# A change to a kernel

A Trainium2 kernel in raw Bass. Each change is traced through the code before it is run; then its result is given, and at the end why.

## The inputs

From the reference program:

~~~python
D_MODEL = 1024
BATCH = 1
SEQ = 512
DEPTH = 2
DEC_BATCH = 8
DEC_SEQ = 8
PAST_LEN = 2048
PAGE_SIZE = 128
N_A = DEPTH // 2
N_B = DEPTH - N_A
MEM_W = D_MODEL // 4
H_MEM = 4
MEM_HD = MEM_W // H_MEM
N_MEM = 256
RET_HD = 128
H_RET = (D_MODEL - MEM_W) // RET_HD
RET_W = H_RET * RET_HD
RET_CHUNK = 128
V_HD = 128
H_MLA = (D_MODEL - MEM_W) // V_HD
MLA_W = H_MLA * V_HD
Q_LORA = 384
KV_LORA = 256
NOPE = 128
ROPE = 64
Q_BLOCK = 128
D_FF = 4 * D_MODEL
ROPE_BASE = 10000.0
EPS = 1e-6
kernel_name = 'yoco_retention_mla_memory_decoder_step'
F32 = jnp.float32
~~~

The reference program's inputs, by name, type and shape:

~~~text
x_prompt: float32 [1, 512, 1024]
x_sample: float32 [8, 8, 1024]
mem_prompt: float32 [1, 256, 1024]
state_ret: float32 [1, 8, 6, 128, 128]
cache_mla: float32 [160, 128, 320]
cache_mem_k: float32 [2, 8, 256, 4, 64]
cache_mem_v: float32 [2, 8, 256, 4, 64]
page_table: int32 [8, 16]
a_norm1: float32 [1, 1024]
a_w_in: float32 [1, 1024, 3328]
a_w_out: float32 [1, 1024, 1024]
b_norm1: float32 [1, 1024]
b_w_in: float32 [1, 1024, 640]
b_q_norm: float32 [1, 384]
b_w_qb: float32 [1, 384, 1152]
b_w_out: float32 [1, 1024, 1024]
kv_norm: float32 [1024]
w_dkv: float32 [1024, 320]
kv_a_norm: float32 [256]
w_uk: float32 [6, 256, 128]
w_uv: float32 [6, 256, 128]
mem_norm: float32 [2, 1024]
w_mem_k: float32 [2, 1024, 256]
w_mem_v: float32 [2, 1024, 256]
mlp_norm: float32 [2, 1024]
w_up: float32 [2, 1024, 4096]
w_down: float32 [2, 4096, 1024]
final_norm: float32 [1024]
~~~

## The kernel

This version passes the check below. Parts that the changes do not touch are left out, as marked.

~~~python
from contextlib import ExitStack
import numpy as np
import concourse.bass as bass
from concourse import mybir
F32 = mybir.dt.float32
F32R = mybir.dt.float32r
I32 = mybir.dt.int32
ALU = mybir.AluOpType
ACT = mybir.ActivationFunctionType
AX = mybir.AxisListType.X
P = 128
D = 1024
KD = D // P
SEQ, NB, TS = 512, 8, 8
# ... lines 15 to 20 stand in the diff
H_RET, RET_W = 6, 768
H_MLA, Q_LORA, KV, NOPE, ROPE = 6, 384, 256, 128, 64
CKR = KV + ROPE
D_FF = 4096
PAST, PAGE = 2048, 128
NPAGES = PAST // PAGE
EPS = 1e-6
MLA_SCALE = float(NOPE + ROPE) ** -0.5
MEM_SCALE = float(MEM_HD) ** -0.5
# ... lines 30 to 39 left out
GROUP = 8
NGROUP = D_FF // (GROUP * P)
NEW = NS
CHUNK = 512
# ... lines 44 to 48 left out
M_MLP = [0, 0]
M_OUT[0] = M_Z + 2 + 4 * H_RET
M_MLP[0] = M_OUT[0] + KD
M_KV = M_MLP[0] + 2 * GROUP * NGROUP
# ... lines 53 to 56 left out
M_END = M_MLP[1] + 2 * GROUP * NGROUP
QB = [0, 6, 1, 2, 7, 3, 8, 4, 5]
NRAW = 4
NSPLIT = 2
LAP = 2 * GROUP
# ... lines 62 to 65 left out
ACTS = KD * TILE
A_RES = BASE
A_XH = A_RES + ACTS
A_XL = A_XH + ACTS
A_MH = A_XL + ACTS
A_ML = A_MH + ACTS
A_RAW = A_ML + ACTS
A_WH = A_RAW + NRAW * KD * P * 4
A_WL = A_WH + NSPLIT * KD * P * 4
A_KT = A_WL + NSPLIT * KD * P * 4
A_MROW = A_KT + DEPTH * 2 * NMEM * 4
A_IDENT = A_MROW + DEPTH * 2 * 512 * 4
A_ONES = A_IDENT + 512
A_GAIN = A_ONES + 512
A_VEC = A_GAIN + 288
A_RSTD = A_VEC + 256
A_SS = A_RSTD + TILE
# ... lines 83 to 97 left out
def freed(n):
    return n - plain(max(0, min(n, M_OUT[1]) - M_QB))
# ... lines 100 to 103 left out
class Count:
    def __init__(self, sem):
        self.sem, self.n, self.lap, self.i, self.at = sem, 0, 0, None, 0
    def enter(self, i, lap):
        self.i, self.lap, self.at = i, lap, self.n
    def leave(self, laps):
        assert self.n - self.at == self.lap, (self.n - self.at, self.lap)
        self.n, self.i = self.at + laps * self.lap, None
    def value(self):
        return self.n if self.i is None else self.i * self.lap + self.n
def at(pos, i, lap=LAP):
    return pos if i is None else i * lap + pos
def halves(ap):
    return ap.rearrange("p (a b) -> p a b", a=2)
def build(nc, t, o):
    with ExitStack() as ctx:
        def sb(name, shape, dtype, where):
            size = int(np.prod(shape[1:])) * 4
            assert where >= BASE and where % 32 == 0 and where + size <= SB_END, (name, where, size)
            return nc.alloc_sbuf_tensor_at(name, shape, dtype, offset=where)
        def sem(name):
            return ctx.enter_context(nc.semaphore(name))
        res = sb("res", [P, KD, ROWS], F32, A_RES)
        xh = sb("xh", [P, KD, ROWS], F32R, A_XH)
# ... lines 128 to 133 stand in the diff
        kT = sb("kT", [P, DEPTH, 2, NMEM], F32, A_KT)
        mrow = sb("mrow", [P, DEPTH, 2, 2 * MEM_W], F32, A_MROW)
        ident = sb("ident", [P, P], F32, A_IDENT)
        ones = sb("ones", [P, P], F32, A_ONES)
        gain = sb("gain", [P, N_GAIN], F32, A_GAIN)
        rstd = sb("rstd", [P, ROWS], F32, A_RSTD)
        ss = sb("ss", [P, ROWS], F32, A_SS)
        sq = sb("sq", [P, ROWS], F32, A_SQ)
        t1 = sb("t1", [P, ROWS], F32, A_T1)
# ... lines 143 to 152 left out
        take = area(A_MH)
# ... lines 154 to 203 left out
        for layer in range(DEPTH):
            tk = area((A_XH, b0)[layer])
# ... lines 206 to 223 left out
        qn = sb("qn", [P, H_MLA, ROWS], F32, A_MH)
        ukT = sb("ukT", [P, H_MLA, KV], F32, A_ML)
        uk = sb("uk", [P, 2, H_MLA, NOPE], F32, A_ML + H_MLA * KV * 4)
        qa = sb("qa", [P, 3, ROWS], F32, A_XH + 3 * TILE)
        uv = sb("uv", [P, 2, H_MLA, P], F32, A_XH + 12288)
        uvs = sb("uvs", [P, 2, H_MLA, P], F32, A_XH)
        CH = 8 * CKR * 4
        page_at = [(w, w + CH // 2) for w in (A_XL + 3 * TILE, A_RAW, A_RAW + CH, A_RAW + 2 * CH)] + [(crow_at, A_RSTD + 8192)]
        pages = [[sb(f"pages{n}_{bb}", [P, 4, CKR], F32, page_at[n][bb]) for bb in range(2)] for n in range(5)]
        cTs = [sb(f"cTs{n}", [P, 20, P], F32, A_XH + n * CH) for n in range(2)]
        mE = sb("mE", [P, 2, CHUNK], F32, A_XH + 2 * CH)
        mPT = sb("mPT", [P, 2, CHUNK], F32, A_RSTD)
        sE = sb("sE", [P, 2, CHUNK], F32, A_RSTD + 4096)
        ols = sb("ols", [P, 2, H_MLA, NS], F32, A_MROW + 4096)
        sPT = sb("sPT", [P, 2, 4, P], F32, A_MROW)
        sA = sb("sA", [P, KV], F32, A_KT)
        table = sb("table", [1, NB * NPAGES], I32, A_XL + 17152)
        sO = sb("sO", [P, KV], F32, A_KT + 1024)
        ytmp = sb("ytmp", [P, KD, ROWS], F32, A_XH)
        yrow = [sb(f"yrow{n}", [P, D], F32, A_MH + n * D * 4) for n in range(RT + 1)]
        vec = sb("vec", [P, 64], F32, A_VEC)
# ... lines 245 to 250 stand in the diff
        w_loaded = [sem(f"w_loaded{s}") for s in range(NRAW)]
        whi_ready, wlo_ready = sem("whi_ready"), sem("wlo_ready")
        acc_ready, acc_free, q_free = sem("acc_ready"), sem("acc_free"), sem("q_free")
        dve_own, act_own = sem("dve_own"), sem("act_own")
        xT_ready = sem("xT_ready")
        res_act = sem("res_act")
        memT_ready, memT_taken = sem("memT_ready"), sem("memT_taken")
# ... lines 258 to 264 stand in the diff
        out_dma, y_out = sem("out_dma"), sem("y_out")
        gate_tanh = sem("gate_tanh")
        me_half, me_sc, me_max, me_exp, me_norm = sem("me_half"), sem("me_sc"), sem("me_max"), sem("me_exp"), sem("me_norm")
        me_tr, me_pt, me_pv, me_hi, me_lo = sem("me_tr"), sem("me_pt"), sem("me_pv"), sem("me_hi"), sem("me_lo")
        ms_kc = [sem(f"ms_kc{n}") for n in range(4)]
        ms_vc = [sem(f"ms_vc{n}") for n in range(4)]
        ms_q, ms_tr, ms_kT = sem("ms_q"), sem("ms_tr"), sem("ms_kT")
        ms_sc, ms_max, ms_exp, ms_ptr, ms_pt, ms_pv, ms_o, ms_otr, ms_hi, ms_lo = (
            sem(f"ms_{n}") for n in ("sc", "max", "exp", "ptr", "pt", "pv", "o", "otr", "hi", "lo"))
# ... lines 274 to 277 left out
        r_var, r_std, r_norm, r_back, r_mix, r_hi, r_lo = (
            sem(f"r_{n}") for n in ("var", "std", "norm", "back", "mix", "hi", "lo"))
# ... lines 280 to 285 left out
        u_half, u_sc, u_max, u_exp, u_norm, u_tr, u_pt, u_pv, u_hi, u_lo = (
            sem(f"u_{n}") for n in ("half", "sc", "max", "exp", "norm", "tr", "pt", "pv", "hi", "lo"))
# ... lines 288 to 293 left out
        left_ready, y_res, y_sq, y_ss, y_out_act = sem("left_ready"), sem("y_res"), sem("y_sq"), sem("y_ss"), sem("y_out_act")
# ... lines 295 to 322 left out
        def _(sp):
            def load(m, src, i=None, k=KD):
                if m >= NRAW or i is not None:
                    sp.wait_ge(wlo_ready, at(m - NRAW + 1, i))
                sp.dma_start(raw[:, m % NRAW, 0:k, :], src).then_inc(w_loaded[m % NRAW], 16)
            for dst, name in ((ident, "c_ident"), (gain, "gains"), (ones, "c_ones")):
# ... lines 329 to 340 left out
            def out_and_mlp(layer, w_out):
                for j in range(KD):
                    load(M_OUT[layer] + j, wcols(w_out, P * j))
                m0 = M_MLP[layer]
# ... lines 345 to 354 left out
            sp.wait_ge(wlo_ready, m - NRAW + 1)
# ... lines 356 to 360 left out
            sp.wait_ge(acc_ready, M_KV + 3)
# ... lines 362 to 372 left out
            for n, j in enumerate(QB):
# ... lines 374 to 377 left out
                sp.wait_ge(wlo_ready, m - NRAW + 1)
# ... lines 379 to 382 left out
            sp.wait_ge(acc_ready, M_OUT[1])
            sp.wait_ge(wlo_ready, M_OUT[1])
# ... lines 385 to 409 left out
        def _(pool):
# ... lines 411 to 434 left out
            pool.wait_ge(x_hi, KD - 2)
# ... lines 436 to 442 left out
            def memory_rows():
                pool.wait_ge(kv_rows, 8)
# ... lines 445 to 473 left out
        def _(pe):
            mm = pe.matmul
            def dense(m, hi, lo, n=HALF, i=None, ready=None, k=None, part=None, half=None, final=None):
                k = k or k_tiles(m)
                part = part or range(k)
                final = k - 1 if final is None else final
                if 0 in part and half != 1:
                    pe.wait_ge(wlo_ready, at(m + 1, i))
                    n_qb = m - 2 - M_QB
                    if i is None and 0 <= n_qb < len(QB) and QB[n_qb] < H_MLA:
                        pe.wait_ge(q_free, plain(n_qb + 1))
                    elif m >= 2 or i is not None:
                        pe.wait_ge(acc_free, at(freed(m - 1), i))
                s = m % NSPLIT
                cols = ((0, 0),) if n != HALF else ((0, 0), (1, HALF)) if half is None else ((half, HALF * half),)
                for kk in part:
                    if ready is not None:
                        pe.wait_ge(ready[0], ready[1](kk))
                    for nth, (w, x) in enumerate(((wh, hi), (wh, lo), (wl, hi))):
                        for c, col in cols:
                            last = mm(ps[:, 2 * (m % 2) + c, 0:n], w[:, s, kk, :], x(kk, col, n),
# ... lines 495 to 506 stand in the diff
                    pe.transpose(ps[:, bank, 0:P], ident[:, :], ident[:, :])
            def x_turn(kk):
                b = X_BANK[kk]
                if kk in X_AFTER:
                    pe.wait_ge(x_lo, X_AFTER[kk] + 1)
                for r in range(RT + 1):
                    if kk == 0:
                        pe.wait_ge(x_in[r], 16)
# ... lines 515 to 519 left out
            def query_step(j, kk):
                if j and kk == 0:
                    pe.wait_ge(x_lo, 3)
                dense(M_Q + j, tiles(xh), tiles(xl), ready=(x_lo, lambda kk: kk + 1), part=range(kk, kk + 1))
            def row_scales():
                pe.wait_ge(diag_ready, 1)
                pe.wait_ge(gain_in, 16 * 3)
                pe.wait_ge(x_lo, 7)
                for r in range(RT):
                    mm(ps[:, 6, P * r:P * r + P], ones[:, :], t1[:, P * r:P * r + P], start=True, stop=True)
                mm(ps[:, 7, 0:NS], ones[0:NS, :], t1[0:NS, SEQ:ROWS], start=True, stop=True).then_inc(ss_ps, 1)
            def memory_turn(n):
                if n == 0:
                    pe.wait_ge(mem_in, 16 * 2)
                    pe.wait_ge(x_lo, KD)
# ... lines 535 to 541 left out
            def memory_scales():
                pe.wait_ge(diag_ready, 2)
                pe.wait_ge(memT_taken, 1)
                for r in range(2):
                    last = mm(ps[:, 4, P * r:P * r + P], ones[:, :], rmem[:, P * r:P * r + P], start=True, stop=True)
                last.then_inc(ss_ps, 1)
            def memory_tile(j):
                layer = j // 4
                dense(M_MEM + j, lambda kk, col, n: mh[:, kk, NMEM * layer:NMEM * layer + n],
                      lambda kk, col, n: ml[:, kk, NMEM * layer:NMEM * layer + n], n=NMEM,
                      ready=(mem_lo, lambda kk: KD * layer + kk + 1))
            def kv_to_rows(m):
                pe.wait_ge(acc_free, M_MEM + m + 1)
                if m >= 2:
                    pe.wait_ge(kv_rows, m - 1)
# ... lines 557 to 562 left out
            def unit_scores_a(u):
                i, b = u // 2, u % 2
                pe.wait_ge(*((me_lo, u) if u else (ms_lo, 2)))
                mm(ps[:, 7, 0:256], qm[0:64, b, P * i:P * i + P], kT[0:64, 0, b, :], start=True, stop=True).then_inc(me_half, 1)
            def unit_half_a(u):
                i, b = u // 2, u % 2
                pe.wait_ge(me_half, u + 1)
                mm(ps[:, 7, 256:512], qm[64:P, b, P * i:P * i + P], kT[64:P, 0, b, :], start=True, stop=True).then_inc(me_sc, 1)
# ... lines 571 to 576 left out
            def unit_values_a(u):
                pe.wait_ge(me_pt, u + 1)
# ... lines 579 to 584 left out
            def sample_keys(layer, b):
# ... lines 586 to 592 left out
                else:
                    pe.wait_ge(std_ready, 6)
# ... lines 595 to 632 left out
            def ret_rows(h):
                zq, zk, zv = (z[:, h % 2, x, :] for x in range(3))
                pe.wait_ge(acc_free, m_z(h, 2) + 1)
                pe.wait_ge(*((r_mix, h) if h else (ms_exp, 2)))
                pe.wait_ge(kv_rows, 8)
# ... lines 638 to 643 left out
                mm(ps[0:NS, 6, 256:256 + NS], zk[:, SEQ:ROWS], zq[:, SEQ:ROWS], start=True, stop=True).then_inc(r_rows, 1)
# ... lines 645 to 694 left out
            def keys_between(first):
                def middle(h):
# ... lines 697 to 759 left out
            for h in range(1, H_RET):
                for part in range(4):
                    u = unit_of(h, part)
                    def middle(h):
# ... lines 764 to 766 left out
                        if u is not None:
# ... lines 768 to 770 left out
                        if u is not None and part == 0:
                            unit_half_a(u)
                    z_tile(h, part, middle, u if part == 2 else None)
                    (ret_scores, ret_update, ret_out, ret_back)[part](h - 1)
                    if u is not None and part % 2:
                        unit_values_a(u)
            def out_part(j, *part):
                dense(M_OUT[0] + j, tiles(mh), tiles(ml), part=part, final=H_RET - 1)
# ... lines 779 to 798 left out
            def out_and_mlp(layer):
                if layer == 1:
                    pe.wait_ge(uv_lo, 1)
                    for j in range(2):
                        dense(M_OUT[1] + j, tiles(mh), tiles(ml), half=1)
                for j in range(2, KD):
                    dense(M_OUT[layer] + j, tiles(mh), tiles(ml))
                x0 = (8, 24)[layer]
                m0, h0 = M_MLP[layer], GROUP * NGROUP * layer
                def group(g):
# ... lines 809 to 824 stand in the diff
            for part in (range(KD - 2), range(KD - 2, KD)):
                dense(M_KV, tiles(xh), tiles(xl), ready=(x_lo, lambda kk: 16 + kk + 1), part=part)
                if 0 in part:
                    stats(16)
            for j in range(1, 3):
                dense(M_KV + j, tiles(xh), tiles(xl))
            stats(18)
            for j in range(5):
                dense(M_BIN + j, tiles(mh), tiles(ml), ready=(mem_lo, lambda kk: 16 + kk + 1) if j == 0 else None)
            pe.wait_ge(std_ready, 5)
            pe.wait_ge(sq_used, 21)
            for r in range(RT):
                mm(ps[:, 5, 64 * r:64 * r + 64], ss[:, P * r:P * r + P], ones[:, 0:64], start=True, stop=True)
            mm(ps[:, 4, 0:NS], ones[:, :], ss[:, SEQ:ROWS], start=True, stop=True).then_inc(ss_ps, 1)
            def qb_tile(n):
                if n < M_OUT[1] - M_QB:
                    dense(M_QB + n, tiles(xh), tiles(xl), ready=(qa_lo, lambda kk: kk + 1) if n == 0 else None)
# ... lines 842 to 883 left out
            pe.wait_ge(acc_free, freed(M_OUT[1]))
            pe.wait_ge(q_free, H_MLA)
# ... lines 886 to 888 left out
            def key_or_value(e):
                if e >= 4:
                    pe.wait_ge((kv_act, kv_dve)[e % 2], (e - 4) // 2 + 1)
                for c in range(2):
                    if e < H_MLA:
                        last = mm(ps[:, e % 4, 0:SEQ], uk[:, c, e, :], cT[:, c, 0:SEQ], start=(c == 0), stop=(c == 1))
                    else:
                        r, half = (e - H_MLA) // 2, (e - H_MLA) % 2
                        last = mm(ps[:, e % 4, 0:3 * P], cT[:, c, P * r:P * r + P],
# ... lines 898 to 945 left out
            def unit_half(q):
# ... lines 947 to 951 left out
                mm(ps[:, q % 2, 0:256], qm[0:64, b, P * i:P * i + P], kT[0:64, 1, b, :], start=True, stop=True).then_inc(u_half, 1)
# ... lines 953 to 1038 left out
            def page_values(n):
# ... lines 1040 to 1044 left out
                for g in range(4):
                    for bb in range(2):
                        last = mm(ps[64 * bb:64 * bb + 64, 7, 0:KV], sPT[:, s % 2, g, 64 * bb:64 * bb + 64], pages[SLOT[n]][bb][:, g, 0:KV],
# ... lines 1048 to 1077 left out
            dense(M_OUT[1], tiles(mh), tiles(ml), half=0)
            turned("back", PAIRS - 1)
            dense(M_OUT[1] + 1, tiles(mh), tiles(ml), half=0)
# ... lines 1081 to 1083 left out
            for h in range(H_MLA):
                for c in range(2):
                    last = mm(ps[:, 6, NS * h:NS * h + NS], uvs[:, c, h, :], ols[:, c, h, :], start=(c == 0), stop=(c == 1))
            last.then_inc(uv_ps, 1)
            out_and_mlp(1)
            for first, stop in ((0, 2), (2, RT + 1)):
                pe.wait_ge(y_ss, 1 if first == 0 else 2)
                if first:
                    pe.wait_ge(y_rms, 1)
                for r in range(first, stop):
                    rows = P if r < RT else NS
                    last = mm(ps[0:rows, 7, 64 * r:64 * r + 64], ss[:, P * r:P * r + rows], ones[:, 0:64], start=True, stop=True)
                last.then_inc(ss_ps, 1)
                pe.wait_ge(acc_free, freed(M_END - 1))
                pe.wait_ge(y_ready, KD if first == 0 else KD + 1)
                for n in range(2 * first, 2 * stop):
# ... lines 1100 to 1102 left out
                        pe.wait_ge((y_row_dve, y_row_act)[(n - 7) % 2], (n - 7) // 2 + 1)
                    for j in range(4):
                        last = pe.transpose(ps[0:rows, (n + 4) % 7, P * j:P * j + P], ytmp[:, 4 * g + j, P * r:P * r + rows], ident[:, :])
                    last.then_inc(y_tr, 1)
        @block.scalar
        def _(act):
            own = Count(act_own)
            def do(ins, count=own):
# ... lines 1111 to 1117 stand in the diff
            def w_head(m, i=None):
                act.wait_ge(w_loaded[m % NRAW], at(loaded_value[m], i, 16 * LAP // NRAW))
                if m >= 2 or i is not None:
                    act.wait_ge(acc_ready, at(m - 1, i))
                k = k_tiles(m)
                do(f(wh[:, m % 2, 0:k, :], raw[:, m % NRAW, 0:k, :], ACT.Copy), C[whi_ready])
            def squares(src, n=ROWS):
                if C[sq_ready].n:
                    act.wait_ge(sq_used, C[sq_ready].n)
                do(f(sq[:, 0:n], src, ACT.Square), C[sq_ready])
            def root_table():
                do(f(vec[:, 60:61], vec[:, 60:61], ACT.Sqrt))
            def root(nth, width, out, n=HALF):
# ... lines 1131 to 1137 stand in the diff
                do(f(dst, src, ACT.Copy, scale=gain[:, g:g + 1]), count)
            for n in range(RT):
                act.dma_start(xrow[:, n, :], t["x_prompt"][0, P * n:P * n + P, :]).then_inc(x_in[n], 16)
            act.dma_start(xsrow[:, :], t["x_sample"].rearrange("b t d -> (b t) d")).then_inc(x_in[RT], 16)
            for j in range(2):
                act.dma_start(raw[:, M_Q + j, :, :], wcols(t["a_w_in"][0], 4 * RET_W + P * j)).then_inc(w_loaded[M_Q + j], 16)
            for n in range(2):
                act.dma_start(memrow[:, n, :], t["mem_prompt"][0, P * n:P * n + P, :]).then_inc(mem_in, 16)
# ... lines 1146 to 1149 left out
            def x_head(kk):
                act.wait_ge(xT_ready, kk + 1)
                head(xh[:, kk, :], pair(X_BANK[kk]), G_A1 + kk, C[x_hi])
            def x_keep(kk):
                do(f(res[:, kk, :], pair(X_BANK[kk]), ACT.Copy), C[res_act])
            def row_roots():
                do(f(vec[0:NS, 48 + RT:49 + RT], vec[0:NS, 48 + RT:49 + RT], ACT.Sqrt, bias=EPS, scale=1.0 / D))
                do(f(vec[:, 48:48 + RT], vec[:, 48:48 + RT], ACT.Sqrt, bias=EPS, scale=1.0 / D), C[std_ready])
# ... lines 1158 to 1160 left out
            def memory_roots():
                do(f(vec[:, 54:56], vec[:, 54:56], ACT.Sqrt, bias=EPS, scale=1.0 / D), C[std_ready])
            def memory_take(n):
                act.wait_ge(memT_ready, n + 1)
                do(f(memT[:, 2 * n:2 * n + 2, :], ps[:, 4 + n, :].rearrange("p (k r) -> p k r", k=2), ACT.Copy), C[memT_taken])
            def query_tile(j):
                act.wait_ge(acc_ready, M_Q + j + 1)
                do(f(halves(qm[:, j, :]), acc(M_Q + j), ACT.Copy), C[acc_free])
            def memory_head(layer, kk):
                c = NMEM * layer
                head(mh[:, kk, c:c + NMEM], memT[:, kk, :], G_MEM + KD * layer + kk, C[mem_hi])
            def kv_to_rows(m):
                act.wait_ge(kv_rows_ps, m + 1)
                col = MEM_W * (m % 4 // 2) + P * (m % 2)
                do(f(mrow[:, m // 4, :, col:col + P], ps[:, 4 + m % 2, 0:2 * P].rearrange("p (r d) -> p r d", r=2), ACT.Copy), C[kv_rows])
            def unit_exp_a(u):
                act.wait_ge(me_max, u + 1)
                for b in range(2):
                    do(f(mem[0]["E"][:, b, :], ps[:, 7, 256 * b:256 * b + 256], ACT.Exp,
                         bias=vec[:, 4 + b:5 + b], scale=MEM_SCALE, accum_out=vec[:, 8 + b:9 + b]), C[me_exp] if b else own)
            def unit_turn_a(u):
                act.wait_ge(me_tr, u + 1)
                do(f(mem[0]["PT"][:, :, :], ps[:, 7, :].rearrange("p (r c) -> p r c", r=2), ACT.Copy), C[me_pt])
            def unit_values_a(u):
                i, h = u // 2, H_RET + u % 2
                act.wait_ge(me_pv, u + 1)
                do(f(mh[:, h, P * i:P * i + P], ps[:, 7, 0:P], ACT.Copy), C[me_hi])
            def sample_keys(layer, b):
# ... lines 1189 to 1191 left out
                do(f(mem[layer]["kcT"][b % 4][:, :, :], ps[:, 4 + b % 2, :].rearrange("p (j m) -> p j m", j=2), ACT.Copy), C[ms_kT])
            def sample_exp(layer, g):
                G, mb = 2 * layer + g, mem[layer]
                act.wait_ge(ms_max, G + 1)
                do(f(mb["ES"][:, :], ps[:, 6, 0:NMEM], ACT.Exp, bias=vec[:, 33:34], scale=MEM_SCALE,
                     accum_out=vec[:, 34:35]), C[ms_exp])
            def sample_turn(layer, g):
                act.wait_ge(ms_ptr, 2 * layer + g + 1)
                do(f(mem[layer]["PTS"][:, :, :], ps[:, 7, 0:256].rearrange("p (r c) -> p r c", r=2), ACT.Copy), C[ms_pt])
            def sample_heads(layer, g):
                act.wait_ge(ms_otr, 2 * layer + g + 1)
                for a in range(2):
                    for j in range(2):
                        src = ps[64 * a:64 * a + 64, 7, P * j:P * j + P].rearrange("p (b h t) -> p b h t", b=4, h=H_MEM)[:, :, 2 * j + a, :]
                        dst = mh[64 * a:64 * a + 64, 6 + j, SEQ + 32 * g:SEQ + 32 * g + 32].rearrange("p (b t) -> p b t", b=4)
                        do(f(dst, src, ACT.Copy), C[ms_hi])
# ... lines 1208 to 1217 left out
            def gate(h):
                act.wait_ge(acc_free, freed(m_z(h, 3) + 1))
# ... lines 1220 to 1267 left out
            w_head(M_Z0 + 3)
# ... lines 1269 to 1274 left out
            w_head(M_MEM)
# ... lines 1276 to 1285 left out
            w_head(M_MEM + 1)
# ... lines 1287 to 1290 left out
            w_head(M_MEM + 2)
            w_head(M_MEM + 3)
            sample_heads(0, 0)
            sample_exp(0, 1)
            w_head(M_MEM + 4)
            sample_turn(0, 1)
            w_head(M_MEM + 5)
            w_head(M_MEM + 6)
            w_head(M_MEM + 7)
# ... lines 1300 to 1302 left out
            w_head(m_z(1, 0))
            kv_to_rows(2)
            kv_to_rows(3)
            for h in range(1, H_RET):
                for part in range(4):
                    u = unit_of(h, part)
                    def middle(h):
# ... lines 1310 to 1313 left out
                        if u is not None:
# ... lines 1315 to 1317 left out
                    z_tile(h, part, middle)
                    if part >= 2:
                        (ret_out, ret_back)[part - 2](h - 1)
                    if u is not None and part % 2:
                        unit_values_a(u)
            last = H_RET - 1
            w_head(M_OUT[0] + 1)
# ... lines 1325 to 1328 left out
            def out_and_mlp(layer, g_next):
                for j in range(KD):
                    w_head(M_OUT[layer] + j + 2)
                    act.wait_ge(acc_free, freed(M_OUT[layer] + j + 1))
                    squares(res[:, j, :])
                    head(xh[:, j, :], res[:, j, :], G_MLP + 8 * layer + j, C[x_hi])
                m0 = M_MLP[layer]
                root((3, 7)[layer], D, rstd[:, :])
# ... lines 1337 to 1346 stand in the diff
                            for c in range(2):
                                part = slice(HALF * c, HALF * c + HALF)
                                act.wait_ge(y_res, c + 1)
                                if c == 0:
                                    act.wait_ge(sq_used, C[sq_ready].n)
                                do(f(sq[:, part], res[:, j, part], ACT.Square), C[y_sq])
                                do(f(ytmp[:, j, part], res[:, j, part], ACT.Copy, scale=gain[:, G_FIN + j:G_FIN + j + 1]), C[y_ready])
                        elif last:
                            act.wait_ge(acc_free, freed(m + 1))
                            squares(res[:, j, :])
                            if g_next is not None:
                                head(xh[:, j, :], res[:, j, :], g_next + j, C[x_hi])
                            else:
                                do(f(ytmp[:, j, :], res[:, j, :], ACT.Copy, scale=gain[:, G_FIN + j:G_FIN + j + 1]), C[y_ready])
# ... lines 1361 to 1370 stand in the diff
            root(4, D, rstd[:, :])
            for m in range(M_KV, M_QB):
                for kk in range(3 * (m - M_KV), min(3 * (m - M_KV) + 3, KD)):
                    head(mh[:, kk, :], res[:, kk, :], G_B1 + kk, C[mem_hi])
                w_head(m + 2)
                act.wait_ge(acc_free, freed(m + 1))
                if m < M_KV + 2:
                    squares(cT[:, m - M_KV, :])
# ... lines 1379 to 1381 left out
                if M_BIN <= m < M_BIN + 3:
                    j = m - M_BIN
                    squares(qa[:, j, :])
                    head(xh[:, j, :], qa[:, j, :], G_BQ + j, C[qa_hi])
            act.wait_ge(ss_ps, 6)
            do(f(rqs[:, :], ps[:, 4, 0:NS], ACT.Sqrt, bias=EPS, scale=1.0 / Q_LORA))
            do(f(vec[:, 42:42 + RT], ps[:, 5, 0:64 * RT:64], ACT.Sqrt, bias=EPS, scale=1.0 / Q_LORA), C[std_ready])
            def qb_tile(n):
# ... lines 1390 to 1396 left out
                if m + 2 < M_OUT[1]:
                    w_head(m + 2)
                if j < H_MLA:
                    act.wait_ge(acc_ready, m + 1)
                    do(f(halves(qn[:, j, :]), acc(m), ACT.Copy), C[q_free])
# ... lines 1402 to 1423 left out
            def keys(n, u):
# ... lines 1425 to 1430 left out
                do(f(cTs[n % 2][:, 4 * u:4 * u + 4, :], ps[:, 4 + x % 2, :].rearrange("p (g k) -> p g k", g=4), ACT.Copy), C[l_keys_act])
            for e in range(0, ITEMS, 2):
# ... lines 1433 to 1437 left out
                if e < H_MLA:
                    do(f(kn[:, e, :], ps[:, e % 4, 0:SEQ], ACT.Copy), C[kv_act])
                else:
                    r, half = (e - H_MLA) // 2, (e - H_MLA) % 2
                    do(f(vrowB[:, r, 3 * P * half:3 * P * half + 3 * P], ps[:, e % 4, 0:3 * P], ACT.Copy), C[kv_act])
            def unit_exp(q):
# ... lines 1444 to 1449 left out
                if q < MEM_UNITS:
                    for b in range(2):
                        do(f(mE[:, q % 2, 256 * b:256 * b + 256], ps[:, q % 2, 256 * b:256 * b + 256], ACT.Exp,
                             bias=vec[:, v + 4 + b:v + 5 + b], scale=MEM_SCALE, accum_out=vec[:, v + 8 + b:v + 9 + b]),
# ... lines 1454 to 1481 left out
            def sample_exp(s):
# ... lines 1483 to 1487 left out
                width = CHUNK if s % 5 else NEW
                do(f(sE[:, s % 2, 0:width], ps[:, 6, 0:width], ACT.Exp, bias=vec[:, 32 + s % 3:33 + s % 3], scale=MLA_SCALE,
                     accum_out=vec[:, 36 + s % 2:37 + s % 2]), C[l_exp])
                if s % 5:
                    do(f(vec[:, 38 + s % 2:39 + s % 2], vec[:, 32 + (s - 1) % 3:33 + (s - 1) % 3], ACT.Exp,
                         bias=vec[:, 32 + s % 3:33 + s % 3], scale=-1.0), C[l_alpha])
# ... lines 1494 to 1522 left out
            for first, stop in ((0, 2), (2, RT + 1)):
                if first == 0:
                    root_table()
                act.wait_ge(ss_ps, 8 if first == 0 else 9)
# ... lines 1527 to 1530 left out
                act.wait_ge(y_inv, 1 if first == 0 else 2)
# ... lines 1532 to 1538 left out
        def _(dve):
            own = Count(dve_own)
            def do(ins, count=own):
                ins.then_inc(count.sem, 1)
                count.n += 1
                dve.wait_ge(count.sem, count.value())
# ... lines 1545 to 1548 left out
            tt, stt, ts, copy = dve.tensor_tensor, dve.scalar_tensor_tensor, dve.tensor_scalar, dve.tensor_copy
            def w_tail(m, i=None):
                dve.wait_ge(whi_ready, at(m + 1, i))
                k = k_tiles(m)
                do(tt(wl[:, m % 2, 0:k, :], raw[:, m % NRAW, 0:k, :], wh[:, m % 2, 0:k, :].bitcast(F32), ALU.subtract), C[wlo_ready])
            def tail(dst, src, g, hi, count):
                do(stt(dst, src, gain[:, g:g + 1], hi.bitcast(F32), ALU.mult, ALU.subtract), count)
            def add_squares(first, n=ROWS):
                dve.wait_ge(sq_ready, C[sq_used].n + 1)
                if first is None:
                    do(tt(ss[:, 0:n], ss[:, 0:n], sq[:, 0:n], ALU.add), C[sq_used])
                else:
                    if first:
                        dve.wait_ge(ss_ps, first)
                    do(copy(ss[:, 0:n], sq[:, 0:n]), C[sq_used])
            def invert(nth, out):
                dve.wait_ge(std_ready, nth)
                do(dve.reciprocal(out, out))
            def scaled(m, out, r):
                dve.wait_ge(acc_ready, m + 1)
                do(tt(halves(out), acc(m), halves(r), ALU.mult), C[acc_free])
            def x_keep(kk):
                dve.wait_ge(x_hi, kk + 1)
                do(copy(res[:, kk, :], pair(X_BANK[kk])))
            def x_tail(kk):
                if kk % 2 == 0:
                    dve.wait_ge(res_act, kk // 2 + 1)
                dve.wait_ge(x_hi, kk + 1)
                tail(xl[:, kk, :], pair(X_BANK[kk]), G_A1 + kk, xh[:, kk, :], C[x_lo])
            def row_diagonals():
                dve.wait_ge(std_ready, 1)
# ... lines 1580 to 1588 left out
            def memory_diagonals():
                dve.wait_ge(std_ready, 2)
# ... lines 1591 to 1596 left out
            def memory_tail(layer, kk):
                if layer == 0 and kk == 0:
                    dve.wait_ge(memT_ready, 4)
                dve.wait_ge(mem_hi, KD * layer + kk + 1)
                c = NMEM * layer
                tail(ml[:, kk, c:c + NMEM], memT[:, kk, :], G_MEM + KD * layer + kk, mh[:, kk, c:c + NMEM], C[mem_lo])
            def memory_tile(j):
                m = M_MEM + j
                dve.wait_ge(acc_ready, m + 1)
                dst = kT[:, j // 4, j % 2, :] if j % 4 < 2 else vT[:, 2 * (j // 4) + j % 2, :]
                do(tt(dst, ps[:, 2 * (m % 2), 0:NMEM], rmem[:, :], ALU.mult), C[acc_free])
            def query_scales():
                dve.wait_ge(acc_free, 2)
# ... lines 1610 to 1627 left out
            def unit_norm_a(u):
                dve.wait_ge(me_exp, u + 1)
# ... lines 1630 to 1709 left out
            def z_take(h, part):
                m, dst = m_z(h, part), z[:, h % 2, part, :]
                if part < 2:
                    dve.wait_ge(acc_ready, m + 1)
# ... lines 1714 to 1721 left out
            def gate(h):
                dve.wait_ge(gate_tanh, h + 1)
# ... lines 1724 to 1762 left out
            w_tail(M_Z0 + 2)
# ... lines 1764 to 1767 left out
            w_tail(M_Z0 + 3)
# ... lines 1769 to 1773 left out
            w_tail(M_MEM)
# ... lines 1775 to 1782 left out
            w_tail(M_MEM + 1)
# ... lines 1784 to 1788 left out
            w_tail(M_MEM + 2)
# ... lines 1790 to 1792 left out
            w_tail(M_MEM + 3)
            sample_low(0, 0)
            memory_tile(2)
            w_tail(M_MEM + 4)
# ... lines 1797 to 1799 left out
            w_tail(M_MEM + 5)
            memory_tile(4)
            w_tail(M_MEM + 6)
            w_tail(M_MEM + 7)
# ... lines 1804 to 1806 left out
            w_tail(m_z(1, 0))
            memory_tile(7)
            dve.wait_ge(consts_in, 16 * 8)
            for h in range(1, H_RET):
                for part in range(4):
                    u = unit_of(h, part)
                    def middle(h):
                        if u is not None and part % 2 == 0:
# ... lines 1815 to 1817 left out
                        if u is not None and part % 2 == 0:
                            unit_norm_a(u)
                    def end(h):
                        (ret_scores, ret_update, ret_out, ret_back)[part](h)
                        if u is not None and part % 2:
                            unit_values_a(u)
                    z_tile(h, part, middle, end)
            last = H_RET - 1
            w_tail(M_OUT[0] + 1)
            for step in (ret_rows, ret_scores, ret_kv, ret_update, ret_out, ret_back):
                step(last)
# ... lines 1829 to 1834 stand in the diff
                    w_tail(M_OUT[layer] + j + 2)
                    add_squares((2, 6)[layer] if j == 0 else None)
                    dve.wait_ge(x_hi, C[x_lo].n + 1)
                    tail(xl[:, j, :], res[:, j, :], G_MLP + 8 * layer + j, xh[:, j, :], C[x_lo])
                m0, h0 = M_MLP[layer], GROUP * NGROUP * layer
                invert((3, 7)[layer], rstd[:, :])
                def group(base, i=None):
                    last = i is None
# ... lines 1843 to 1863 stand in the diff
                                dve.wait_ge(x_hi, C[x_lo].n + 1)
                                tail(xl[:, j, :], res[:, j, :], g_next + j, xh[:, j, :], C[x_lo])
# ... lines 1866 to 1875 stand in the diff
            invert(4, rstd[:, :])
            def rotary(m, outs, r, signal, between=None):
                dve.wait_ge(acc_ready, m + 1)
                do(tt(halves(t1[:, :]), acc(m), halves(ropeCb[:, :]), ALU.mult))
                if between is not None and between < M_OUT[1]:
                    w_tail(between)
                for a in range(4):
                    b = 32 * (a ^ 1)
                    do(tt(halves(t2[32 * a:32 * a + 32, :]), acc(m)[b:b + 32], halves(ropeSb[b:b + 32, :]), ALU.mult), C[acc_free] if a == 3 else own)
                if r is None:
                    do(tt(outs, t1[:, :], t2[:, :], ALU.add), signal)
                    return
                do(tt(t1[:, :], t1[:, :], t2[:, :], ALU.add))
                for nth, (out, a, b) in enumerate(outs):
                    do(tt(out, t1[a:b, :], r[a:b, :], ALU.mult), signal if nth == len(outs) - 1 else own)
            dve.wait_ge(b_in, 16 * 4)
            def input_tails(first, stop):
                for kk in range(first, stop):
                    dve.wait_ge(mem_hi, 16 + kk + 1)
                    tail(ml[:, kk, :], res[:, kk, :], G_B1 + kk, mh[:, kk, :], C[mem_lo])
            for m in range(M_KV, M_QB):
                if m < M_KV + 2:
                    if m > M_KV:
                        input_tails(3, 6)
                    scaled(m, cT[:, m - M_KV, :], rstd[:, :])
                    w_tail(m + 2)
# ... lines 1902 to 1904 left out
                elif m == M_KV + 2:
                    do(dve.memset(krz[:, :, :], 0.0))
                    input_tails(6, KD)
                    rotary(m, ((krz[0:64, 0, :], 0, 64), (krz[64:P, 1, :], 64, P)), rstd[:, :], own, m + 2)
                elif m < M_BIN + 3:
                    j = m - M_BIN
                    scaled(m, qa[:, j, :], rstd[:, :])
                    w_tail(m + 2)
                    add_squares(5 if j == 0 else None)
                    dve.wait_ge(qa_hi, j + 1)
                    tail(xl[:, j, :], qa[:, j, :], G_BQ + j, xh[:, j, :], C[qa_lo])
                else:
                    scaled(m, qm[:, m - M_BIN - 3, :], rstd[:, :])
                    w_tail(m + 2)
# ... lines 1919 to 1921 left out
                    else:
                        for c in range(2):
                            do(stt(cT[:, c, :], cT[:, c, :], gain[:, G_KVA + c:G_KVA + c + 1], rcn[:, :], ALU.mult, ALU.mult),
                               C[c_done] if c else own)
            mem_queries(1)
            def qb_tile(n):
# ... lines 1928 to 1936 left out
                elif m + 2 < M_OUT[1]:
                    w_tail(m + 2)
# ... lines 1939 to 1962 left out
            for k in range(ITEMS):
# ... lines 1964 to 1979 left out
                if k % 2:
# ... lines 1981 to 1983 left out
                    else:
                        r, half = (k - H_MLA) // 2, (k - H_MLA) % 2
# ... lines 1986 to 2048 left out
            def sample_max(s):
                dve.wait_ge(l_sc, s + 1)
                width = CHUNK if s % 5 else NEW
# ... lines 2052 to 2115 left out
            for first, stop in ((0, 2), (2, RT + 1)):
                dve.wait_ge(y_rms, 1 if first == 0 else 2)
# ... lines 2118 to 2179 left out
~~~

## The check

Each version is built for the chip and then run in the instruction-level simulator with its race detector on. The run must end, and the outputs must be finite and agree with the reference within bounds. A version can fail by a data race, a semaphore race, a deadlock, NaN or inf, wrong values, a read of memory that it has not written, or a refusal by the build. The simulator fills memory that was never written with NaN and refuses most reads of bytes that still belong to an earlier tile.

## Change 1, to the kernel above

~~~diff
--- before.py
+++ after.py
@@ -15,6 +15,7 @@
 NS = NB * TS
 ROWS = SEQ + NS
 HALF = ROWS // 2
+LEFT, NEAR = 320, 256
 RT = SEQ // P
 DEPTH = 2
 H_MEM, MEM_HD, NMEM, MEM_W = 4, 64, 256, 256
@@ -128,6 +129,8 @@
         xl = sb("xl", [P, KD, ROWS], F32R, A_XL)
         mh = sb("mh", [P, KD, ROWS], F32R, A_MH)
         ml = sb("ml", [P, KD, ROWS], F32R, A_ML)
+        xhl = sb("xhl", [P, 2 * KD * ROWS], F32R, A_XH)
+        mhl = sb("mhl", [P, 2 * KD * ROWS], F32R, A_MH)
         raw = sb("raw", [P, NRAW, KD, P], F32, A_RAW)
         wh = sb("wh", [P, NSPLIT, KD, P], F32R, A_WH)
         wl = sb("wl", [P, NSPLIT, KD, P], F32R, A_WL)
@@ -245,6 +248,15 @@
         ps = ctx.enter_context(nc.psum_tensor("ps", [P, 8, 512], F32))
         def acc(m, n=HALF):
             return ps[:, 2 * (m % 2):2 * (m % 2) + 2, 0:n]
+        flat = ps[:, :, :].rearrange("p b c -> p (b c)")
+        def main(m, a=0, b=ROWS):
+            c = 1024 * (m % 2) + 512 - LEFT
+            return flat[:, c + a:c + b]
+        def near(m):
+            c = 1024 * (m % 2) + 512 + ROWS - LEFT
+            return flat[:, c:c + NEAR]
+        def far(m):
+            return ps[:, 4 + m % 2, 0:ROWS - NEAR]
         consts_in = sem("consts_in")
         mem_in, gain_in = sem("mem_in"), sem("gain_in")
         x_in = [sem(f"x_in{r}") for r in range(RT + 1)]
@@ -258,7 +270,7 @@
         diag_ready, scale_taken = sem("diag_ready"), sem("scale_taken")
         x_hi, x_lo = sem("x_hi"), sem("x_lo")
         sq_ready, sq_used = sem("sq_ready"), sem("sq_used")
-        h_hi, h_lo = sem("h_hi"), sem("h_lo")
+        h_hi, h_lo, cross_taken = sem("h_hi"), sem("h_lo"), sem("cross_taken")
         ss_ps, std_ready = sem("ss_ps"), sem("std_ready")
         mem_hi, mem_lo = sem("mem_hi"), sem("mem_lo")
         kv_rows_ps, kv_rows = sem("kv_rows_ps"), sem("kv_rows")
@@ -495,12 +507,33 @@
                                       start=(kk == 0 and nth == 0), stop=(kk == final and nth == 2))
                 if final in part:
                     last.then_inc(left_ready if half == 0 else acc_ready, 1)
+            def dense_apart(m, hi, lo, both, ready=None, part=range(KD)):
+                if 0 in part:
+                    pe.wait_ge(wlo_ready, m + 1)
+                    pe.wait_ge(acc_free, freed(m - 1))
+                s = m % NSPLIT
+                for kk in part:
+                    if ready is not None:
+                        pe.wait_ge(ready[0], ready[1](kk))
+                    first, final = kk == 0, kk == KD - 1
+                    x0 = ROWS * kk + LEFT
+                    step = KD * ROWS - LEFT
+                    low = min(x0, 2 * LEFT)
+                    middle = both[:, low:low + 2 * step].rearrange("p (a b) -> p a b", a=2)[:, :, x0 - low:x0 - low + NEAR]
+                    mm(main(m, 0, LEFT), wh[:, s, kk, :], hi[:, kk, 0:LEFT], start=first, stop=False)
+                    c = 1024 * (m % 2) + 512
+                    mm(flat[:, c:c + 512].rearrange("p (a b) -> p a b", a=2), wh[:, s, kk, :], middle, start=first, stop=False)
+                    mm(far(m), wh[:, s, kk, :], lo[:, kk, NEAR:ROWS], start=first, stop=final)
+                    mm(main(m, 0, LEFT), wl[:, s, kk, :], hi[:, kk, 0:LEFT], start=False, stop=final)
+                    last = mm(main(m, LEFT, ROWS), wl[:, s, kk, :], hi[:, kk, LEFT:ROWS], start=False, stop=final)
+                if KD - 1 in part:
+                    last.then_inc(acc_ready, 1)
             def tiles(a):
                 return lambda kk, col, n: a[:, kk, col:col + n]
             def stats(squares):
                 pe.wait_ge(sq_used, squares)
                 for c in range(2):
-                    last = mm(ps[:, 4 + c, 0:HALF], ones[:, :], ss[:, HALF * c:HALF * c + HALF], start=True, stop=True)
+                    last = mm(ps[:, 6 + c, 0:HALF], ones[:, :], ss[:, HALF * c:HALF * c + HALF], start=True, stop=True)
                 last.then_inc(ss_ps, 1)
             def warm(turns, bank):
                 for _ in range(turns):
@@ -809,16 +842,18 @@
                     base = LAP * g
                     for j in range(GROUP):
                         if j == 0 and g == 0:
-                            dense(m0, tiles(xh), tiles(xl), ready=(x_lo, lambda kk: x0 + kk + 1), part=range(KD - 2))
+                            dense_apart(m0, xh, xl, xhl, ready=(x_lo, lambda kk: x0 + kk + 1), part=range(KD - 2))
                             stats((8, 29)[layer])
-                            dense(m0, tiles(xh), tiles(xl), ready=(x_lo, lambda kk: x0 + kk + 1), part=range(KD - 2, KD))
+                            dense_apart(m0, xh, xl, xhl, ready=(x_lo, lambda kk: x0 + kk + 1), part=range(KD - 2, KD))
                         else:
-                            dense(m0 + base + j, tiles(xh), tiles(xl))
-                    for j in range(KD - 1):
-                        dense(m0 + base + GROUP + j, tiles(mh), tiles(ml),
-                              ready=(h_lo, lambda kk: h0 + GROUP * g + kk + 1) if j == 0 else None)
-                    for half in range(2):
-                        dense(m0 + base + LAP - 1, tiles(mh), tiles(ml), half=half)
+                            dense_apart(m0 + base + j, xh, xl, xhl)
+                    for j in range(KD):
+                        m = m0 + base + GROUP + j
+                        if m < M_END - 1:
+                            dense_apart(m, mh, ml, mhl, ready=(h_lo, lambda kk: h0 + GROUP * g + kk + 1) if j == 0 else None)
+                    if m == M_END - 1:
+                        for half in range(2):
+                            dense(m, tiles(mh), tiles(ml), half=half)
                 for g in range(NGROUP):
                     group(g)
             out_and_mlp(0)
@@ -1111,7 +1146,7 @@
                 ins.then_inc(count.sem, 1)
                 count.n += 1
                 act.wait_ge(count.sem, count.value())
-            C = {s: Count(s) for s in (whi_ready, q_free, x_hi, sq_ready, h_hi, std_ready, mem_hi, kv_rows, gate_tanh, me_exp, me_pt,
+            C = {s: Count(s) for s in (whi_ready, q_free, x_hi, sq_ready, h_hi, cross_taken, std_ready, mem_hi, kv_rows, gate_tanh, me_exp, me_pt,
                                        me_hi, ms_kT, ms_exp, ms_pt, ms_hi, r_act, r_std, r_hi, qa_hi, res_act, memT_taken, acc_free,
                                        kv_act, u_exp, u_pt, u_hi, l_keys_act, l_new, l_exp, l_alpha, uv_hi, y_ready, y_rms, y_row_act, y_sq)}
             f = act.activation
@@ -1131,7 +1166,7 @@
                 root_table()
                 act.wait_ge(ss_ps, nth)
                 if n == HALF:
-                    do(f(halves(out), ps[:, 4:6, 0:HALF], ACT.Sqrt, bias=EPS, scale=1.0 / width), C[std_ready])
+                    do(f(halves(out), ps[:, 6:8, 0:HALF], ACT.Sqrt, bias=EPS, scale=1.0 / width), C[std_ready])
                 else:
                     do(f(out, ps[:, 4, 0:n], ACT.Sqrt, bias=EPS, scale=1.0 / width), C[std_ready])
             def head(dst, src, g, count):
@@ -1337,10 +1372,14 @@
                 def group(base, i=None):
                     last = i is None
                     for j in range(GROUP):
-                        act.wait_ge(acc_free, at(freed(m0 + base + j + 1), i))
+                        m = m0 + base + j
+                        act.wait_ge(acc_ready, at(m + 1, i))
+                        do(f(t1[:, 0:NEAR], near(m), ACT.Copy))
+                        do(f(t1[:, NEAR:ROWS], far(m), ACT.Copy), C[cross_taken])
+                        w_head(m + 2, i)
+                        act.wait_ge(acc_free, at(freed(m + 1), i))
                         do(f(t2[:, :], t1[:, :], ACT.Square))
                         do(f(mh[:, j, :], t2[:, :], ACT.Copy), C[h_hi])
-                        w_head(m0 + base + j + 2, i)
                     for j in range(KD):
                         m = m0 + base + GROUP + j
                         if last and m == M_END - 1:
@@ -1361,10 +1400,10 @@
                         if m + 2 < M_END:
                             w_head(m + 2, i)
                 with act.Fori(0, NGROUP - 1) as i:
-                    for c, lap in ((own, GROUP), (C[whi_ready], LAP), (C[h_hi], GROUP)):
+                    for c, lap in ((own, 2 * GROUP), (C[cross_taken], GROUP), (C[whi_ready], LAP), (C[h_hi], GROUP)):
                         c.enter(i, lap)
                     group(0, i)
-                for c in (own, C[whi_ready], C[h_hi]):
+                for c in (own, C[cross_taken], C[whi_ready], C[h_hi]):
                     c.leave(NGROUP - 1)
                 group(LAP * (NGROUP - 1))
             out_and_mlp(0, G_KVN)
@@ -1829,6 +1868,11 @@
             def add_residual(m, j, i=None):
                 dve.wait_ge(acc_ready, at(m + 1, i))
                 do(tt(halves(res[:, j, :]), halves(res[:, j, :]), acc(m), ALU.add), C[acc_free])
+            def add_apart(m, j, i=None):
+                dve.wait_ge(acc_ready, at(m + 1, i))
+                do(tt(res[:, j, :], res[:, j, :], main(m), ALU.add))
+                do(tt(res[:, j, 0:NEAR], res[:, j, 0:NEAR], near(m), ALU.add))
+                do(tt(res[:, j, NEAR:ROWS], res[:, j, NEAR:ROWS], far(m), ALU.add), C[acc_free])
             def out_and_mlp(layer, g_next):
                 for j in range(KD):
                     add_residual(M_OUT[layer] + j, j)
@@ -1843,21 +1887,23 @@
                     for j in range(GROUP):
                         m = m0 + base + j
                         dve.wait_ge(acc_ready, at(m + 1, i))
-                        do(stt(halves(t1[:, :]), acc(m), 0.0, halves(rstd[:, :]), ALU.max, ALU.mult), C[acc_free])
+                        dve.wait_ge(cross_taken, at(h0 + base // 2 + j + 1, i, GROUP))
+                        do(tt(t1[:, :], t1[:, :], main(m), ALU.add))
+                        do(stt(t1[:, :], t1[:, :], 0.0, rstd[:, :], ALU.max, ALU.mult), C[acc_free])
+                        w_tail(m + 2, i)
                         dve.wait_ge(h_hi, at(h0 + base // 2 + j + 1, i, GROUP))
                         do(tt(ml[:, j, :], t2[:, :], mh[:, j, :].bitcast(F32), ALU.subtract), C[h_lo])
-                        w_tail(m + 2, i)
                     for j in range(KD):
                         m = m0 + base + GROUP + j
                         if last and m == M_END - 1:
                             for c in range(2):
-                                dve.wait_ge(*((acc_ready, M_END) if c else (left_ready, 2 * NGROUP + 2)))
+                                dve.wait_ge(*((acc_ready, M_END) if c else (left_ready, 3)))
                                 part = slice(HALF * c, HALF * c + HALF)
                                 do(tt(res[:, j, part], res[:, j, part], ps[:, 2 * (m % 2) + c, 0:HALF], ALU.add), C[y_res])
                                 dve.wait_ge(y_sq, c + 1)
                                 do(tt(ss[:, part], ss[:, part], sq[:, part], ALU.add), C[y_ss])
                             continue
-                        add_residual(m, j, i)
+                        add_apart(m, j, i)
                         if last:
                             add_squares((3, 7)[layer] if j == 0 else None)
                             if g_next is not None:
@@ -1866,10 +1912,10 @@
                         if m + 2 < M_END:
                             w_tail(m + 2, i)
                 with dve.Fori(0, NGROUP - 1) as i:
-                    for c, lap in ((C[wlo_ready], LAP), (C[acc_free], LAP), (C[h_lo], GROUP)):
+                    for c, lap in ((own, 3 * GROUP), (C[wlo_ready], LAP), (C[acc_free], LAP), (C[h_lo], GROUP)):
                         c.enter(i, lap)
                     group(0, i)
-                for c in (C[wlo_ready], C[acc_free], C[h_lo]):
+                for c in (own, C[wlo_ready], C[acc_free], C[h_lo]):
                     c.leave(NGROUP - 1)
                 group(LAP * (NGROUP - 1))
             out_and_mlp(0, G_KVN)
~~~

### Trace

1. Hunks, in order.
- `LEFT, NEAR = 320, 256`.
- `xhl` and `mhl`: F32R tensors at A_XH and A_MH, 2*8*576 = 9216 elements per partition.
- `flat`, `main`, `near`, `far`: PSUM views; the last three lie in banks 0 to 5.
- New semaphore `cross_taken`.
- New `dense_apart`; `stats` moves from banks 4,5 to 6,7.
- The PE MLP loop uses `dense_apart` for all tiles except M_END-1.
- ACT: `C` gains cross_taken; `root` reads 6:8; the up phase copies near and far to t1; `w_head` moves; the laps change.
- DVE: `add_apart`; the up phase adds main; `w_tail` moves; the left_ready wait becomes 3; own enters the loop.

2. PSUM geometry. For m%2 = 0, main is flat[192:768]: bank 0 columns 192..511, then bank 1 columns 0..255. `near` is flat[768:1024], bank 1 columns 256..511. `far` is bank 4, columns 0..319. For m%2 = 1 these become banks 2, 3 and 5. The matmul outputs are 192..512, 512..1024, far 0..320, 192..512 and 512..768. Each stays in one bank and none exceeds 512 columns. The DVE read of main spans two banks, and the Trainium skill's advanced-details page allows one instruction to read several.

3. Does `middle` pick the right bytes? step = 4608-320 = 4288.
- kk=0: x0=320, low=320; block 0 starts at 320 (hi[0,320]) and block 1 at 320+4288 = 4608 (lo[0,0]).
- kk=1: x0=896, low=640, slice 256..512; the blocks start at 896 and 5184 = 4608+576, so lo[1,0].
- kk=7: x0=4352, low=640, slice 3712..3968 inside 4288; low+2*step = 9216, exactly the end. Block 1 starts at 8640 = 4608+4032, lo[7,0].

`A_XL = A_XH + ACTS` and `A_ML = A_MH + ACTS` make hi and lo adjacent. The bytes are right, and xh, xl, mh and ml are written as F32R before use under the x_lo and h_lo waits.

4. Are all three products present? wh*hi covers 0:320 and 320:576; wh*lo covers 0:256 in near and 256:576 in far; wl*hi covers 0:320 and 320:576. The sum is complete.

5. Start bits. At kk=0 the first matmul clears bank 2(m%2). `middle` clears bank 2(m%2)+1 while writing both main's tail and near, in one instruction. `far` clears its own bank. Both wl products use start=False onto bits already set. No second start falls in a bank of an open group, which is the trap the PSUM page describes. `stats` between the two parts of m0 writes banks 6,7 only, so it does not clear far in bank 4 or 5. near never receives stop=True; that page says last_mm has no observable effect. Whether the simulator objects is not printed, so a small doubt remains.

6. Up tile handshake, at m0. PE raises acc_ready to m0+1. ACT copies near then far into t1, the second raising cross_taken, and then runs `w_head(m0+2)`, whose wait is acc_ready m0+1, already met. DVE waits for acc_ready and cross_taken, adds main, and releases acc_free with the stt. `w_tail(m0+2)` needs whi_ready m0+3, which ACT gives before its acc_free wait. ACT then squares t1. DVE waits for h_hi only after w_tail. PE for m0+2 needs wlo_ready m0+3 and acc_free for m0. There is no cycle. Heads for m0 and m0+1 come from the out phase (j=6,7).

7. Does ACT overwrite t1 while DVE uses it? For m+1, ACT's copy follows its Square of m, which followed acc_free of m, raised by DVE's last t1 access. The race is closed. t2: ACT writes it for m+1 after acc_free m+1, while DVE's subtraction for m precedes that stt in completed order, since `do` waits. mh[:, 0] of the next group is written after an acc_ready that follows all earlier down matmuls; the skill says matmuls complete in program order.

The first t1 copy in a layer waits for acc_ready m0+1, behind x_lo for every kk, so behind DVE's earlier t1 work.

8. Bank conflicts. In an up tile DVE reads main only after cross_taken, so ACT and DVE do not meet in bank 2(m%2)+1. PE meanwhile writes m+1 in the other set and far bank. In a down tile only DVE reads. At the turn from down m-1 to up m, DVE may read far(m-1) while ACT reads far(m), in banks of opposite parity. PE's far(m+2) waits for acc_free covering m.

9. Could far(m0) meet older readers of bank 4 or 5? It waits for x_lo x0+1, which follows DVE's and ACT's earlier work because each `do` waits and x_lo follows x_hi. Moved stats: in layer 1 `uv_lo` and the chain above drain banks 6,7. stats(18) needs squares of cT, which needed rstd and so root(4)'s read. The later sums in banks 4,5 wait for std_ready 5. Other bank 6/7 uses in the omitted PE lines after that follow root 5's read. `root` reads 6:8 with the same ss_ps counts.

10. Laps. ACT own per group: 8 near copies + 8 Squares = 16 = 2*GROUP. cross_taken 8, h_hi 8, whi_ready 8+8 = 16. DVE own: 8 main adds + 2*8 in add_apart = 24 = 3*GROUP. acc_free 16, wlo_ready 16, h_lo 8. The `leave` assertions hold. cross_taken targets: layer 0 first 1; in the loop i*8+j+1, a middle trip i=1, j=3 giving 12; last group base=48 gives 24+j+1, ending at 32. Layer 1 starts at h0=32, giving 33, ending at 64.

11. left_ready. Formerly eight group ends plus the two M_OUT[1] halves gave 2*NGROUP+2 = 10 at the last tile. Now only those two halves and M_END-1 increment, so 3 is right. Printed lines show no other waiter; omitted lines cannot be checked. At M_END-1 the PE loop skips dense_apart and then runs both dense halves with m = M_END-1. In other groups the `if` is false. DVE's split path reads columns 0:288 of each bank, matching dense.

12. Down tile values: add_apart adds main to res, near to 0:256 and far to 256:576, with acc_free on the last. Each instruction has one PSUM input. ACT's squares of these tiles in the last group wait for acc_free, so see finished res.

13. Weighing. No fault follows from the printed lines. The riskiest new access is ACT's write of t1 from near and far beside DVE's use; ACT's `acc_free` wait before Square, and `cross_taken` before DVE's add, close it. The residual risks are near's missing stop, a left_ready waiter in omitted code, and the strided view across two activation buffers. The forecast is a pass.

Verdict before the run: it passes the check (chance of passing: 86 in 100).

### Result

The version read memory that it had not written, or went out of bounds.

~~~text
RuntimeError: Attempt to read data for sbuf tensor xhl_54 (id: 11) accessed memory that's potentially conflicting with
  - xh_50 (line 124, 
~~~

## Trying a fix

The message, cut after `line 124, `, reports a read through `xhl_54` that meets `xh_50`. Line 124 belongs to `xh_50` and is the shared `alloc_sbuf_tensor_at` call in `sb`. The change adds `xhl = sb("xhl", ...)` at `A_XH`, a second tensor over both buffers. `head` writes `xh` and `tail` writes `xl`; then `dense_apart` at kk=0 forms `middle` from `xhl`, starting at element 320. The address is right and x_lo orders the read, but those bytes still belong to `xh` and `xl`. No instruction ever writes through `xhl`. `mhl` has the same slip over `mh` and `ml`. Writer and reader need one tensor, with the halves as views of it. Making the halves views at the allocations serves all existing writers and readers and keeps the two-block matmul.

~~~diff
--- before.py
+++ after.py
@@ -126,10 +126,8 @@
             return ctx.enter_context(nc.semaphore(name))
         res = sb("res", [P, KD, ROWS], F32, A_RES)
-        xh = sb("xh", [P, KD, ROWS], F32R, A_XH)
-        xl = sb("xl", [P, KD, ROWS], F32R, A_XL)
-        mh = sb("mh", [P, KD, ROWS], F32R, A_MH)
-        ml = sb("ml", [P, KD, ROWS], F32R, A_ML)
         xhl = sb("xhl", [P, 2 * KD * ROWS], F32R, A_XH)
         mhl = sb("mhl", [P, 2 * KD * ROWS], F32R, A_MH)
+        xh, xl, mh, ml = (both[:, KD * ROWS * n:KD * ROWS * (n + 1)].rearrange("p (k r) -> p k r", k=KD)
+                          for both in (xhl, mhl) for n in range(2))
         raw = sb("raw", [P, NRAW, KD, P], F32, A_RAW)
         wh = sb("wh", [P, NSPLIT, KD, P], F32R, A_WH)
~~~

Every write to the four halves now belongs to `xhl` or `mhl`, so `middle` reads its own tensor's bytes. Offsets, the two 9216-element extents and all semaphore counts stay the same. Overlays such as `qa` already share bytes with these buffers. The remaining risks are a left-out line that needs a tensor handle, a check that covers the gap between `middle`'s two blocks, and the missing stop on `near`. A pass is more likely than not. Chance of passing: 77 in 100.

The patched version passed the check.

The pass confirms that ownership by name was the fault: the views keep every address, operand and wait, so the patched program does the same as the failing one and only the check is quieted. It gives up nothing of the change. The run does not test the `mhl` views apart from the `xhl` ones, and the patched version was not run on a chip.

## Why change 1 failed

The deciding rule is stated in the check, which refuses most reads of bytes that still belong to an earlier tile. Before the change, `dense` in the MLP read through `tiles(xh)`, `tiles(xl)`, `tiles(mh)` and `tiles(ml)`, so each buffer was read under the name that wrote it. On a chip the operand is an address pattern, the halves are adjacent and `x_lo` orders writes before reads, so only the checker objects to this; the failing version on a chip was not run.

The trace in hindsight. Step 3 went wrong: "The bytes are right, and xh, xl, mh and ml are written as F32R before use". The first half holds. The second proves writes under four names, while the reads use `xhl` and `mhl`. It assumed that equal addresses were enough for the simulator.

The diff showed otherwise: `xhl` and `mhl` appear after their allocation only as the `both` argument of `dense_apart`, and never as a destination. Set beside the check's sentence on bytes that belong to an earlier tile, this settles the case before any run.

Step 13 listed "the strided view across two activation buffers" as a leftover risk but did not test it, and ranked the `t1` handshake above it. Its sentence "No fault follows from the printed lines" is false: the second allocation, the reads through it and the check's rule are all printed. The laps of step 10, the `left_ready` count of step 11, the offsets of `middle` and the bank ranges of step 2 hold, and the patched version keeps all of those lines.

To carry over. When a raw kernel adds a second SBUF allocation over live bytes so that one access can span two buffers, find, for the bytes that each read takes, a write under that new name before the read. If there is none and the bytes still belong to the old name, this simulator refuses most such reads even where addresses and semaphores are right.
